# A change to a kernel

A Trainium2 kernel in raw Bass. Each change is traced through the code before it is run; then its result is given, and at the end why.

## The inputs

From the reference program:

~~~python
D_MODEL = 1024
BATCH = 1
SEQ = 1024
DEPTH = 1
DEC_BATCH = 8
DEC_SEQ = 4
PAST_LEN = 2048
PAGE_SIZE = 128
HEAD_DIM = 64
A_HEADS = 8
A_WIDTH = A_HEADS * HEAD_DIM
B_HEADS = 8
B_KV_HEADS = 2
B_GROUP = B_HEADS // B_KV_HEADS
B_WIDTH = B_HEADS * HEAD_DIM
B_KV_WIDTH = B_KV_HEADS * HEAD_DIM
MIX_WIDTH = A_WIDTH + B_WIDTH
DECAY_LORA = 64
ICLR_LORA = 64
GATE_LORA = 128
SHIFT_W = 3 * A_WIDTH + DECAY_LORA + ICLR_LORA + GATE_LORA
IN_W = SHIFT_W + B_WIDTH + 2 * B_KV_WIDTH
WINDOW = 128
ATTN_BLOCK = 128
N_GROUPS = 4
EXPERTS_PER_GROUP = 4
N_EXPERTS = N_GROUPS * EXPERTS_PER_GROUP
TOP_K_INNER = 2
EXPERT_FF = 512
MOE_BLOCK = 128
RMS_EPS = 1e-6
LNX_EPS = 64e-5
DECAY_OFFSET = 0.5
kernel_name = "hymba_rwkv7_swa_sink_hiermoe_step"
~~~

## The kernel

This version passes the check below. Parts that the changes do not touch are left out, as marked.

~~~python
import numpy as np
import concourse.bass as bass
from concourse import mybir
from contextlib import ExitStack
F32 = mybir.dt.float32
I32 = mybir.dt.int32
U8 = mybir.dt.uint8
ALU = mybir.AluOpType
ACT = mybir.ActivationFunctionType
AX = mybir.AxisListType
P = 128
D = 1024
KB = D // P
SEQ = 1024
DB, DT = 8, 4
NS = DB * DT
TOK = SEQ + NS
HD = 64
# ... lines 19 to 21 left out
GRP = BH // BKV
# ... lines 23 to 26 left out
NE = NG * EPG
FF = 512
HP = AH // 2
NT = SEQ // P
W = 1 + SEQ + DB * (DT + 1)
W1 = W - 1
G3 = [(0, 355), (355, 355), (710, 355)]
# ... lines 34 to 40 stand in the diff
NC = SEQ // CH
NB_ = 2
JB = NT // NB_
DECAY = float(np.exp(-0.5))
# ... lines 45 to 48 left out
ORDER = [KK_, VV_, 0, 1, 2, 3, LORA] + [f(hp) for hp in range(HP) for f in (K_, V_, R_)] + [GD]
THIRDS = [(0, 0), (1, 0), (0, 1), (1, 1), (0, 2), (1, 2)] + [(n, g) for n in range(2, 20) for g in range(3)]
ARENA = 20 * W + KB * W + HP * W1 + 15504
# ... lines 52 to 54 left out
kvs_ok cache_in bias_in level_in level_ok sc_ps sc_ok m_ok e_ok p_norm pt_ps pt_ok ob_ps ob_ok gam_ok gamma_ok
rt_ps rt_act rt_dve r_eye rl_ps rl_ok rc_ps rc_ok rg_ps rg_ok ru_ps ru_ok rx_ps rx_ok rxt_ps rxt_ok rm_ps rm_ok
rra_ps re_ok rs_ps rs_ok ryl_ps ryl_ok rsc_ps rsb_ok ryy_ps ry_ok sf_ps sf_ok
sa_pe sa_act sa_dve r_dve r_act r_pe
# ... lines 59 to 66 stand in the diff
    head_ones = (i[:, None] // HD == i[None, :] // HD) * 1.0
    strict = (i[:, None] < i[None, :]) * 1.0
    r, k = i % CH, np.arange(CH)
    m64 = np.concatenate([r[:, None] < k[None, :], r[:, None] <= k[None, :]], axis=1) * 1.0
    eye64 = np.tile(np.eye(HD), (2, 1))
    ones = np.ones((P, P))
# ... lines 73 to 79 stand in the diff
        low = (k[:, None] // (2 * m) == k[None, :] // (2 * m)) & (k[:, None] % (2 * m) >= m) & (k[None, :] % (2 * m) < m)
        levels += [np.tile(low, (2, 1)), np.tile(low.T, (2, 1))]
    level = np.concatenate(levels, axis=1).astype(np.float32)
    slopes = 2.0 ** (-8.0 * np.arange(1, BH + 1) / BH)
    j = np.arange(2 * P)
# ... lines 85 to 88 left out
    j = np.arange(WIN)
    dist = t[:, None] + WIN - j[None, :]
    old = np.where(dist < WIN, dist, -1)
    jb, jt = np.arange(NS) // DT, np.arange(NS) % DT
    new = np.where((b[:, None] == jb) & (jt[None, :] <= t[:, None]), t[:, None] - jt[None, :], -1)
    dist = np.concatenate([old, new], axis=1)
# ... lines 95 to 102 stand in the diff
    ctx = ExitStack()
    with ctx:
        def sem(name):
            return ctx.enter_context(nc.semaphore(name))
        def sb(name, shape, dt=F32):
            return ctx.enter_context(nc.sbuf_tensor(name, shape, dt))
        table = sb("table", [P, sum(TABLE_W.values())])
        at, T = 0, {}
# ... lines 111 to 113 left out
        ident = T["ident"]
# ... lines 115 to 121 left out
        stat = sb("stat", [P, 64])
# ... lines 123 to 129 left out
        def part(at, n):
            assert at + n <= ARENA, (at, n)
            return arena[:, at:at + n]
# ... lines 133 to 208 left out
        NTT = NT + 1
        MX = pT[:, 0:8, 1:1 + TOK]
        X20 = 8 * W
        X2 = part(X20, NTT * D).rearrange("p (t d) -> p t d", t=NTT)
# ... lines 213 to 218 left out
        h2 = part(VM0, 2 * D).rearrange("p (s d) -> p s d", s=2)
        sqj2 = part(F0 + 8192 + D, D)
        h2T = part(VM0 + 2 * D, 2 * D).rearrange("p (s b t) -> p s b t", s=2, b=KB)
        gffn = part(F0 + 8192, D)
        wr20 = part(F0 + 8192 + 2 * D, KB * 20).rearrange("p (b n) -> p b n", b=KB)
        rbias = part(F0 + 8192 + 2 * D + 160, 20)
# ... lines 225 to 232 stand in the diff
        R0 += 2 * CAP
# ... lines 234 to 249 stand in the diff
        eup = [ew[:, n * 12288 + 4096:n * 12288 + 8192].rearrange("p (b f) -> p b f", b=KB) for n in range(2)]
        edown = [ew[:, n * 12288 + 8192:(n + 1) * 12288].rearrange("p (b d) -> p b d", b=FF // P) for n in range(2)]
        XB = CAP - P
        xgA = part(0, 2 * D).rearrange("p (s d) -> p s d", s=2)
        xgB = part(2 * D, 2 * D).rearrange("p (s d) -> p s d", s=2)[0:XB]
        xgT = part(4 * D, 2 * KB * CAP).rearrange("p (s b c) -> p s b c", s=2, b=KB)
        eact = part(4 * D + 2 * KB * CAP, 2 * 4 * CAP).rearrange("p (s f c) -> p s f c", s=2, f=4)
        assert 4 * D + 2 * KB * CAP + 10 * CAP <= X20
        egl = part(4 * D + 2 * KB * CAP + 8 * CAP, 2 * CAP).rearrange("p (s c) -> p s c", s=2)
        Y0 = E0 + 24576
        eyA = part(Y0, 2 * D).rearrange("p (s d) -> p s d", s=2)
        assert Y0 + 2 * D <= F0 + 8192 + 2 * D + 180
# ... lines 262 to 269 stand in the diff
        s = {n: sem(n) for n in SEMS.split()}
        block = ctx.enter_context(nc.Block())
        def last_third(n):
            return n + 4 if n < 2 else 3 * n + 2
        def w_total(n):
# ... lines 275 to 280 stand in the diff
            if i < NT:
                return ap[:, :, 1 + i * P:1 + (i + 1) * P]
            return ap[:, :, 1 + SEQ:W].rearrange("p b (q t) -> p b q t", t=DT + 1)[:, :, :, 1:]
        def row(h):
            return slice(h % 2 * HD, (h % 2 + 1) * HD)
# ... lines 286 to 301 left out
        def alone(eng):
            eng.nop().then_inc(s["passed"], 1)
        @block.sync
        def _(sp):
            sp.dma_start(table[:, :], i["c_table"]).then_inc(s["consts"], 16)
            def load_x(t):
                if t >= 4:
                    sp.wait_ge(s["hT_ps"], 2 * (t - 3))
                src = i["x_prompt"][0, t * P:(t + 1) * P, :] if t < NT else i["x_sample"].rearrange("b t d -> (b t) d")
                sp.dma_start(xt[0:toks(t), t % 4, :], src).then_inc(s[f"x{t % 4}"], 16)
# ... lines 312 to 314 left out
            for n, k in zip(VECS, VEC_ROWS):
                dst = vecs_rows[at:at + k, :]
                src = i[n]
                if n == "r_k":
                    src = src[0].rearrange("(a b) d -> a (b d)", b=2)
                elif n == "attn_norm_g":
                    src = src[0].rearrange("(kv g d) -> g kv d", kv=2, g=GRP)
                    dst = dst.rearrange("g (kv d) -> g kv d", kv=2)
                else:
                    src = src[0].rearrange("(a b) -> a b", b=P)
                sp.dma_start(dst, src).then_inc(s["vecs_in"], 16)
                at += k
            def load_w(n):
                if n >= 3:
                    sp.wait_ge(s["p_ps"], last_third(n - 3) + 1)
                pos = ORDER[n]
                dst = wr[:, n % 3]
                src = i["w_in"][0].rearrange("(b p) c -> p b c", p=P)
                if Q_ <= pos < Q_ + GRP:
                    for kv in range(BKV):
                        c = SHIFT_W + HD * (kv * GRP + pos - Q_)
                        sp.dma_start(dst[:, :, kv * HD:(kv + 1) * HD], src[:, :, c:c + HD]).then_inc(s[f"w{n % 3}"], 16)
                else:
                    c = SRC_BLOCK[pos] * P
                    sp.dma_start(dst, src[:, :, c:c + P]).then_inc(s[f"w{n % 3}"], 16)
# ... lines 340 to 351 left out
            for dst, src in ((kc, "cache_win_k"), (vc, "cache_win_v")):
                sp.dma_start(dst, i[src][0].rearrange("b k v d -> k b (v d)")).then_inc(s["cache_in"], 16)
# ... lines 354 to 356 left out
            sp.dma_start(sinkb, i["attn_sink"].to_broadcast([P, BH])).then_inc(s["bias_in"], 16)
            for kv in range(BKV):
                sp.dma_start(sinks[:, kv:kv + 1], sink[kv * GRP:(kv + 1) * GRP][:, None, None].to_broadcast([GRP, NS, 1])).then_inc(s["bias_in"], 16)
# ... lines 360 to 363 left out
            sp.dma_start(o["cache_win_v_prompt"][0, 0].rearrange("t v d -> t (v d)"), vtok[:, NT - 1, :]).then_inc(s["win_out"], 16)
            for n, (dst, src) in enumerate((("cache_win_k_sample", "cache_win_k"), ("cache_win_v_sample", "cache_win_v"))):
                flat = lambda ap: ap[0].rearrange("b t v d -> b t (v d)")
                sp.dma_start(flat(o[dst])[:, 0:WIN - DT, :], flat(i[src])[:, DT:, :]).then_inc(s["win_out"], 16)
                sp.dma_start(flat(o[dst])[:, WIN - DT:, :], kvnew[:, n * P:(n + 1) * P]).then_inc(s["win_out"], 16)
# ... lines 369 to 414 left out
            sp.dma_start(X2[:, 0:NT, :], i["x_prompt"][0].rearrange("(t p) d -> p t d", p=P)).then_inc(s["x2_in"], 16)
            sp.dma_start(X2[0:NS, NT, :], i["x_sample"].rearrange("b t d -> (b t) d")).then_inc(s["x2_in"], 16)
            sp.dma_start(gffn, i["norm_ffn_g"].to_broadcast([P, D])).then_inc(s["g_in"], 16)
            sp.dma_start(gfin, i["norm_final_g"][None, :].to_broadcast([P, D])).then_inc(s["g_in"], 16)
            sp.dma_start(wr20[:, :, 0:NG], i["w_route_group"][0].rearrange("(b p) n -> p b n", p=P)).then_inc(s["g_in"], 16)
            sp.dma_start(wr20[:, :, NG:NG + NE], i["w_route_expert"][0].rearrange("(b p) n -> p b n", p=P)).then_inc(s["g_in"], 16)
            sp.dma_start(rbias[:, 0:NG], i["b_route_group"].to_broadcast([P, NG])).then_inc(s["g_in"], 16)
            sp.dma_start(rbias[:, NG:NG + NE], i["b_route_expert"].to_broadcast([P, NE])).then_inc(s["g_in"], 16)
# ... lines 423 to 436 stand in the diff
            rounds = sp.value_load(nround[0:1, 0:1], min_val=1, max_val=ROUNDS)
            with sp.Fori(0, ROUNDS) as r:
                with sp.If(rounds > r):
# ... lines 440 to 442 left out
                    with sp.Fori(1, NE // 2) as q:
                        for a in range(2):
                            sp.wait_ge(s["ya_ps"], 3 * (NE * r + 2 * q + a) - 3)
# ... lines 446 to 457 stand in the diff
        G512 = [(0, 512), (512, 512), (1024, NS)]
        def y_of(hp, n):
            return YT[hp][:, n * 512:(n + 1) * 512] if n < 2 else yS[:, hp, :]
# ... lines 461 to 466 left out
        def _(pe):
# ... lines 468 to 470 left out
            pe.transpose(ps[:, 7, 0:nv], vecs_rows[:, :], ident[0:nv, 0:nv]).then_inc(s["vec_ps"], 1)
# ... lines 472 to 503 left out
            def lora(hp):
                c = slice(hp * P, (hp + 1) * P)
                if hp == 0:
# ... lines 507 to 510 left out
                    pe.wait_ge(s["ob_ok"], NT)
# ... lines 512 to 705 left out
            def product(b, bank, lhs, rhs):
                for h in range(2 * JB):
                    for e in range(2):
                        last = pe.matmul(ps[row(e), 4 * b + bank, h * CH:(h + 1) * CH], lhs(e, h), rhs(e, h), start=True, stop=True)
                return last
# ... lines 711 to 898 left out
            pe.matmul(ps[:, 7, NTT * NE:2 * NTT * NE], T["ones"], rt_["OHs"], start=True, stop=True).then_inc(s["r_pe"], 1)
            def turn(g, a, first):
                pe.wait_ge(s[f"xg{a}"], 16 * g + (32 - 16 * a))
                for j in range(2):
                    if not first:
                        pe.wait_ge(s["xa_ok"], 2 * g + (j - 1))
                    for k in range(4):
                        last = pe.transpose(ps[:, j, k * P:(k + 1) * P], xgA[:, a, (4 * j + k) * P:(4 * j + k + 1) * P], ident)
                    last.then_inc(s["xa_ps"], 1)
                if not first:
                    pe.wait_ge(s["xb_ok"], g)
# ... lines 910 to 912 left out
                last.then_inc(s["xb_ps"], 1)
            def gate_up(g, a, first):
                pe.wait_ge(s["xa_ok"], 2 * g + 2)
                pe.wait_ge(s["xb_ok"], g + 1)
                pe.wait_ge(s[f"w{a}"], WBASE[a] + 24 * g + (48 - 24 * a))
                for f in range(4):
                    if not (first and f < 2):
                        pe.wait_ge(s["ac_ok"], 4 * g + (f - 1))
# ... lines 921 to 924 left out
                    last.then_inc(s["gu_ps"], 1)
            def down(g, a, first):
                pe.wait_ge(s["ac_ok"], 4 * g + 4)
                for n in range(2):
                    if not first:
                        if n == 0:
                            pe.wait_ge(s["yo_act"], g)
                        else:
                            pe.wait_ge(s["yo_dve"], 2 * g)
                    for k in range(4):
                        last = pe.matmul(ps[:, 5 + n, :], eact[:, a, k, 0:P], edown[a][:, k, n * 512:(n + 1) * 512], start=(k == 0), stop=(k == 3))
                    last.then_inc(s["ya_ps"], 1)
                for k in range(4):
                    for j in range(TQ):
                        last = pe.matmul(ps[j * XB:(j + 1) * XB, 7, 0:TD], eact[:, a, k, P:CAP], edown[a][:, k, j * TD:(j + 1) * TD],
                                         start=(k == 0), stop=(k == 3), tile_position=(0, j * XB))
                last.then_inc(s["ya_ps"], 1)
            pe.wait_ge(s["n_rounds"], 1)
            rounds = pe.value_load(nround[0:1, 0:1], min_val=1, max_val=ROUNDS)
            with pe.Fori(0, ROUNDS) as r:
# ... lines 945 to 953 stand in the diff
                    gate_up(g0, 0, True)
                    turn(g0 + 1, 1, False)
                    down(g0, 0, True)
                    gate_up(g0 + 1, 1, False)
                    with pe.Fori(1, NE // 2) as q:
# ... lines 959 to 966 left out
                    pe.wait_ge(s["round_done"], r + 1)
                    alone(pe)
        @block.scalar
        def _(act):
            def norm(t):
                n = toks(t)
                act.wait_ge(s[f"x{t % 4}"], 16 * (t // 4 + 1))
                act.activation(sqj[0:n, :], xt[0:n, t % 4, :], ACT.Square, accum_out=stat[0:n, t:t + 1]).then_inc(s["sumsq"], 1)
                act.wait_ge(s["ms_ok"], t + 1)
                act.activation(stat[0:n, 20 + t:21 + t], stat[0:n, 10 + t:11 + t], ACT.Sqrt).then_inc(s["std_ok"], 1)
            def evict(q):
                n, g = THIRDS[q]
                a, m = G3[g]
                pos = ORDER[n]
# ... lines 981 to 984 left out
                act.copy(pT[:, pos, a:a + m], ps[:, q % 2, 0:m]).then_inc(s["p_ok"], 1)
                if n >= 6 and g == 2:
                    act.wait_ge(s["p_ok"], q + 1)
                    c = SRC_BLOCK[pos]
                    act.copy(pT[:, pos, 1 + SEQ:W:DT + 1], shT[:, c * DB:(c + 1) * DB]).then_inc(s["prev_ok"], 1)
# ... lines 990 to 1002 left out
            def square(hp):
                act.wait_ge(s["mixed"], 2 + 3 * hp)
                act.activation(tD, pT[:, K_(hp), 1:W], ACT.Square, scale=V["k_k"][:, hp:hp + 1]).then_inc(s["kk_sq"], 1)
            def exps(hp):
# ... lines 1007 to 1010 left out
                act.activation(PINV[hp], tE[:, 0:SEQ], ACT.Exp, scale=DECAY).then_inc(s["exps"], 1)
                act.activation(tA[:, 0:SEQ], tA[:, 0:SEQ], ACT.Exp, scale=-DECAY).then_inc(s["exps"], 1)
                act.activation(tE[:, 0:SEQ], tE[:, 0:SEQ], ACT.Exp, scale=-DECAY).then_inc(s["exps"], 1)
                act.activation(raw_sample(tA), raw_sample(tA), ACT.Exp, scale=-DECAY).then_inc(s["exps"], 1)
            def root(hp):
# ... lines 1016 to 1018 left out
                act.activation(tD, tD, ACT.Exp, scale=-0.5).then_inc(s["kk_std"], 1)
# ... lines 1020 to 1122 left out
            for hp in range(HP):
# ... lines 1124 to 1138 left out
                for b in range(NB_):
                    m = 2 * hp + b
                    act.wait_ge(s["rg_ps"], m + 1)
                    act.copy(ZG[:, b, :, :, HD:], ps[:, 4 * b + 3, :].rearrange("p (u j c) -> p u j c", u=2, j=JB)).then_inc(s["rg_ok"], 1)
                for lv in range(1, LV):
                    for b in range(NB_):
                        act.wait_ge(s["ru_ps"], nth(hp, b, lv, LV - 1))
                        act.copy(U[:, b].rearrange("p h t -> p (h t)"), ps[:, 4 * b, :]).then_inc(s["ru_ok"], 1)
                for b in range(NB_):
                    m = 2 * hp + b
                    for u in range(2):
                        act.wait_ge(s["rm_ps"], 2 * m + u + 1)
                        act.copy(M[:, b, u].rearrange("p j c -> p (j c)"), ps[:, 4 * b + u, :]).then_inc(s["rm_ok"], 1)
                for b in range(NB_):
                    m = 2 * hp + b
                    act.wait_ge(s["ryl_ps"], m + 1)
                    act.copy(by_chunk(YT[hp], b), ps[:, 4 * b + 2:4 * b + 4, 0:JB * CH].rearrange("p e (j t) -> p e j t", j=JB)).then_inc(s["ryl_ok"], 1)
            act.wait_ge(s["sf_ps"], 1)
            act.copy(Sout, ps[0:HD, 6, :]).then_inc(s["sf_ok"], 1)
# ... lines 1158 to 1162 left out
            act.copy(shout2, ps[0:1 + DB, 7, 0:2 * P]).then_inc(s["ptail_ok"], 1)
# ... lines 1164 to 1169 left out
            act.activation(gms[:, 0:TOK], gms[:, 0:TOK], ACT.Exp, scale=-0.5).then_inc(s["f_std"], 1)
            act.wait_ge(s["ys_ps"], 1)
            act.copy(yS[:, :, :], ps[:, 6, 0:HP * NS].rearrange("p (h t) -> p h t", h=HP)).then_inc(s["ys_ok"], 1)
            for hp in range(HP):
# ... lines 1174 to 1177 left out
                act.activation(gsq[:, SEQ:TOK], yS[:, hp, :], ACT.Square).then_inc(s["f_sq"], 1)
# ... lines 1179 to 1187 left out
                act.activation(grs[:, 0:TOK], grs[:, 0:TOK], ACT.Exp, scale=-0.5).then_inc(s["f_std"], 1)
            for t in range(NTT):
# ... lines 1190 to 1193 left out
                act.activation(sqj2[0:n, :], X2[0:n, t, :], ACT.Square, accum_out=stat[0:n, t:t + 1]).then_inc(s["sumsq"], 1)
                act.wait_ge(s["sumsq"], NTT + t + 1)
                act.activation(stat[0:n, 10 + t:11 + t], stat[0:n, t:t + 1], ACT.Sqrt, scale=1.0 / D, bias=eps[0:n, 0:1]).then_inc(s["std_ok"], 1)
                for j in range(2):
# ... lines 1198 to 1200 left out
                    act.copy(h2T[:, t % 2, 4 * j:4 * j + 4, 0:n], ps[:, 4 + j, 0:4 * n].rearrange("p (k c) -> p k c", k=4)).then_inc(s["hT_ok"], 1)
            act.wait_ge(s["r_dve"], 1)
            act.activation(rt_["gb"], rt_["ga"], ACT.Exp).then_inc(s["r_act"], 1)
            act.wait_ge(s["r_dve"], 2)
            act.activation(rt_["m2"], rt_["m2"], ACT.Exp).then_inc(s["r_act"], 1)
            def turned(g, a):
                for j in range(2):
                    act.wait_ge(s["xa_ps"], 2 * g + (j + 1))
                    act.copy(xgT[:, a, 4 * j:4 * j + 4, 0:P], ps[:, j, :].rearrange("p (k c) -> p k c", k=4)).then_inc(s["xa_ok"], 1)
            def silu(g, a, first):
                for f in range(4):
                    act.wait_ge(s["gu_ps"], 4 * g + (f + 1))
# ... lines 1213 to 1259 stand in the diff
        @block.vector
        def _(dve):
            chain = [0]
            def link(ins):
                chain[0] += 1
                ins.then_inc(s["dve"], 1)
                dve.wait_ge(s["dve"], chain[0])
            def mix(pos, tmp):
                c = SRC_BLOCK[pos]
                block = pT[:, pos, 1:W]
                dve.tensor_copy(tails[:, c, :], pT[:, pos, SEQ:W:DT + 1]).then_inc(s["tails_ok"], 1)
                link(dve.tensor_tensor(tmp, pT[:, pos, 0:W1], block, ALU.subtract))
                return dve.scalar_tensor_tensor(block, tmp, V["mu_shift"][:, c:c + 1], block, ALU.mult, ALU.add)
            def x_scale(t):
                n = toks(t)
                dve.wait_ge(s["sumsq"], t + 1)
                dve.tensor_scalar(stat[0:n, 10 + t:11 + t], stat[0:n, t:t + 1], 1.0 / D, RMS_EPS, ALU.mult, ALU.add).then_inc(s["ms_ok"], 1)
                dve.wait_ge(s["std_ok"], t + 1)
                link(dve.reciprocal(stat[0:n, 30 + t:31 + t], stat[0:n, 20 + t:21 + t]))
                dve.tensor_scalar(xt[0:n, t % 4, :], xt[0:n, t % 4, :], stat[0:n, 30 + t:31 + t], None, ALU.mult).then_inc(s["h_ok"], 1)
            def x_turned(t):
# ... lines 1281 to 1283 left out
                for j in range(2):
                    dve.wait_ge(s["hT_ps"], 2 * t + j + 1)
                    g = V["norm_mix_g"][:, 4 * j:4 * j + 4]
                    src = ps[:, 2 + 2 * (t % 2) + j, 0:4 * n].rearrange("p (k c) -> p k c", k=4)
                    dst = cols(hT[:, 4 * j:4 * j + 4, :], t)
                    if t < NT:
                        dve.tensor_tensor(dst, src, g[:, :, None].to_broadcast([P, 4, n]), ALU.mult).then_inc(s["hT_ok"], 1)
# ... lines 1291 to 1311 left out
                    last = dve.tensor_tensor_scan(tE[:, c * P:(c + 1) * P], T["ones"], tA[:, c * P:(c + 1) * P], 0.0, ALU.mult, ALU.add)
# ... lines 1313 to 1352 left out
            def a_masked(u):
# ... lines 1354 to 1359 left out
                src = ps[:, 2:4, :].rearrange("p b (g k) -> p (b g) k", g=2)
# ... lines 1361 to 1410 left out
            m64 = T["m64"][:, None, :].to_broadcast([P, JB, P])
# ... lines 1412 to 1417 left out
            def r_masked(hp, b):
# ... lines 1419 to 1421 left out
                for u in range(2):
                    src = ps[:, 4 * b + u, :].rearrange("p (j c) -> p j c", j=JB)
# ... lines 1424 to 1443 left out
            def r_reads(hp):
# ... lines 1445 to 1447 left out
                for e in range(2):
                    src = ps[:, 3 + 4 * e, :].rearrange("p (j t) -> p j t", j=NT)
                    last = dve.tensor_tensor(y[:, e, 1 - e:], y[:, e, 1 - e:], src[:, 1 - e:], ALU.add)
                last.then_inc(s["ry_ok"], 1)
            def r_outer(hp, b):
                m = 2 * hp + b
                dve.wait_ge(s["rra_ps"], m + 1)
                src = ps[:, 4 * b + 2:4 * b + 4, :].rearrange("p e (a j t) -> p a e j t", a=2, j=JB)
                r = by_chunk(r_of(hp), b)
                dve.tensor_tensor(r, src[:, 0], r, ALU.add).then_inc(s["re_ok"], 1)
                dve.tensor_tensor(by_chunk(z_of(hp), b), src[:, 1], T["eye64"][:, None, None, :].to_broadcast([P, 2, JB, HD]), ALU.add).then_inc(s["re_ok"], 1)
            def r_states(hp, b):
# ... lines 1460 to 1462 left out
                dve.tensor_tensor(by_chunk(NBT[hp], b), ps[:, 4 * b:4 * b + 2, 0:JB * CH].rearrange("p e (j t) -> p e j t", j=JB),
                                  g[:, :, :, None].to_broadcast([P, 2, JB, HD]), ALU.mult).then_inc(s["rs_ok"], 1)
# ... lines 1465 to 1497 left out
            dve.memset(eps[:, 1:2], LNX_EPS).then_inc(s["eps_ok"], 1)
            dve.wait_ge(s["f_std"], 1)
            for g in range(GRP):
                dve.scalar_tensor_tensor(MX[:, g, 0:SEQ], MX[:, g, 0:SEQ], V["attn_norm_g"][:, g:g + 1], gms[:, 0:SEQ], ALU.mult, ALU.mult)\
                   .then_inc(s["f_mx"], 1)
                dve.scalar_tensor_tensor(MX[:, g, SEQ:TOK], qs[:, g * NS:(g + 1) * NS], V["attn_norm_g"][:, g:g + 1],
                                         gms[:, SEQ:TOK], ALU.mult, ALU.mult).then_inc(s["f_mx"], 1)
            for hp in range(HP):
                dve.wait_ge(s["f_mean"], hp + 1)
                dve.tensor_tensor(YT[hp], YT[hp], ps[:, 0:2, :].rearrange("p b c -> p (b c)"), ALU.subtract)
                dve.tensor_tensor(yS[:, hp, :], yS[:, hp, :], ps[:, 2, 0:NS], ALU.subtract).then_inc(s["f_yc"], 1)
# ... lines 1509 to 1511 left out
                dst, dsts = MX[:, 4 + hp, 0:SEQ], MX[:, 4 + hp, SEQ:TOK]
# ... lines 1513 to 1517 left out
                dve.tensor_tensor(dst, dst, ps[:, 6:8, :].rearrange("p b c -> p (b c)"), ALU.mult).then_inc(s["f_mx"], 1)
                dve.tensor_tensor(dsts, dsts, ps[:, 5, NS:2 * NS], ALU.mult).then_inc(s["f_mx"], 1)
            dve.wait_ge(s["x2_in"], 32)
            for t in range(NTT):
                n = toks(t)
                dve.wait_ge(s["g_ps"], t + 1)
                dve.tensor_tensor(X2[0:n, t, :], X2[0:n, t, :], ps[0:n, 2 * (t % 2):2 * (t % 2) + 2, :].rearrange("p b c -> p (b c)"), ALU.add)\
                   .then_inc(s["g_x2"], 1)
                dve.wait_ge(s["g_x2"], t + 1)
                dve.wait_ge(s["std_ok"], NTT + t + 1)
                if t == 0:
# ... lines 1529 to 1535 stand in the diff
            by = lambda n, k: X[n].rearrange("p (t k) -> p t k", k=k)
            wide = lambda ap, k: ap[:, :, None].to_broadcast([P, NTT, k])
            lg = by("lg", 20)
            first4 = T["iota"][:, 0:4][:, None, :].to_broadcast([P, NTT, 4])
            def first_max(src, top, out, tmp):
                link(dve.tensor_tensor(tmp, src, wide(top, 4), ALU.is_equal))
                link(dve.scalar_tensor_tensor(out, first4, -4.0, tmp, ALU.add, ALU.mult))
                link(dve.tensor_reduce(X["den"], out, AX.X, ALU.min))
                link(dve.tensor_tensor(out, out, wide(X["den"], 4), ALU.is_equal))
# ... lines 1545 to 1549 left out
            dve.tensor_tensor(by("ga", 4), lg[:, :, 0:NG], wide(X["m"], 4), ALU.subtract).then_inc(s["r_dve"], 1)
# ... lines 1551 to 1556 left out
            link(dve.tensor_reduce(X["m1"], leg, AX.X, ALU.max))
            first_max(leg, X["m1"], oh1, oh2)
            link(dve.scalar_tensor_tensor(leg, oh1, -1e30, leg, ALU.mult, ALU.add))
            link(dve.tensor_reduce(X["m2"], leg, AX.X, ALU.max))
            dve.wait_ge(s["r_act"], 1)
            first_max(leg, X["m2"], oh2, by("ga", 4))
            dve.tensor_tensor(X["m2"], X["m2"], X["m1"], ALU.subtract).then_inc(s["r_dve"], 1)
            link(dve.tensor_reduce(X["gw"], by("gb", 4), AX.X, ALU.add))
            for name, oh in (("OH1", oh1), ("OH2", oh2)):
                O = X[name].rearrange("p (t g j) -> p t g j", t=NTT, g=NG)
                link(dve.tensor_tensor(O, by("ohg", 4)[:, :, :, None].to_broadcast([P, NTT, NG, EPG]),
                                       oh[:, :, None, :].to_broadcast([P, NTT, NG, EPG]), ALU.mult))
                link(dve.tensor_tensor(by(name, NE), by(name, NE), wide(T["valid"], NE), ALU.mult))
            dve.tensor_tensor(X["OHs"], X["OH1"], X["OH2"], ALU.add).then_inc(s["r_dve"], 1)
            dve.wait_ge(s["r_act"], 2)
            link(dve.tensor_scalar(X["den"], X["m2"], 1.0, None, ALU.add))
# ... lines 1573 to 1578 stand in the diff
            rank, tot = by("rank", NE), by("tot", NE)
            link(dve.memset(X["cnt"], 0.0))
            for t in range(NTT):
                link(dve.tensor_tensor(rank[:, t, :], rank[:, t, :], X["cnt"], ALU.add))
                link(dve.tensor_tensor(X["cnt"], X["cnt"], tot[:, t, :], ALU.add))
            for k, name in enumerate(("OH1", "OH2")):
# ... lines 1585 to 1595 stand in the diff
                link(dve.tensor_tensor(X["nr"], X["nr"], X["cmp"], ALU.add))
            dve.tensor_copy(nround[:, :], X["nr"]).then_inc(s["n_rounds"], 1)
            def turned(g, a):
                dve.wait_ge(s["xb_ps"], g + 1)
                dve.tensor_copy(xgT[:, a, :, P:CAP], ps[:, 2, 0:KB * XB].rearrange("p (k c) -> p k c", k=KB)).then_inc(s["xb_ok"], 1)
            def product(g, a):
# ... lines 1602 to 1614 stand in the diff
                with dve.If(rounds > r):
                    steps = [0]
                    def again(ins):
                        steps[0] += 1
                        ins.then_inc(s["dve_r"], 1)
                        dve.wait_ge(s["dve_r"], STEPS * r + steps[0])
                    for m in range(2 * NTT):
                        if m >= 2:
                            dve.wait_ge(s["hot_ps"], 2 * NTT * r + m - 1)
                        dve.tensor_scalar(hot[:, m % 2, :], T["iota"], X["rk"][:, m:m + 1], None, ALU.is_equal).then_inc(s["hot"], 1)
# ... lines 1625 to 1667 stand in the diff
        def _(pool):
            pool.memset(hT[:, :, 0:1], 0.0)
            pool.memset(hT[:, :, 1 + SEQ:W:DT + 1], 0.0).then_inc(s["pad_zero"], 1)
            pool.wait_ge(s["level_in"], 16)
# ... lines 1672 to 1679 left out
            def link(ins):
                chain[0] += 1
                ins.then_inc(s["pool"], 1)
                pool.wait_ge(s["pool"], chain[0])
# ... lines 1684 to 1692 left out
            for t in range(DT):
# ... lines 1694 to 1699 left out
                for vh in range(2):
                    q = slice(vh * HD, (vh + 1) * HD)
                    v = svv[q, t, 5, vh * (HD // 2):(vh + 1) * (HD // 2)]
                    last = pool.tensor_tensor(stm[q], svv[q, t, 2, :][:, None, :].to_broadcast([HD, HD // 2, HD]), v[:, :, None].to_broadcast([HD, HD // 2, HD]), ALU.mult)
                link(last)
                link(pool.tensor_tensor(sst, sst, stm, ALU.add))
# ... lines 1706 to 1715 stand in the diff
                with pool.If(rounds > r):
                    pool.wait_ge(s["i_ok"], r + 1)
                    for e in range(NE):
                        if e >= 2:
                            pool.wait_ge(s["xb_ps"], NE * r + (e - 1))
# ... lines 1721 to 1735 stand in the diff
    import concourse.bacc as bacc
    from concourse.bass_utils import run_bass_kernel_spmd
    nc = bacc.Bacc("TRN2", target_bir_lowering=False, num_devices=1)
    arrays, ins, outs = {}, {}, {}
    for name, a in {**inputs, **constants()}.items():
        a = np.ascontiguousarray(a)
        arrays[f"in_{name}"] = a
        ins[name] = nc.dram_tensor(f"in_{name}", a.shape, mybir.dt.from_np(a.dtype), kind="ExternalInput").ap()
# ... lines 1744 to 1755 left out
~~~

## The check

Each version is built for the chip and then run in the instruction-level simulator with its race detector on. The run must end, and the outputs must be finite and agree with the reference within bounds. A version can fail by a data race, a semaphore race, a deadlock, NaN or inf, wrong values, a read of memory that it has not written, or a refusal by the build. The simulator fills memory that was never written with NaN and refuses most reads of bytes that still belong to an earlier tile. The race detector takes semaphore waits and drains, with what follows from them, as order. Queue order serves between TensorE's matmuls and transposes, except in the row-tile case below; on another engine it does not order a compute instruction's write after an earlier compute instruction's read, whatever the distance. It also counts as data races, when nothing orders them, two engines on one PSUM bank and 32-partition quadrant, reads included; two matmuls from different row tiles of one tiling mode into one bank and quadrant; and two Pool instructions in which different Q7 cores both read or both write the same 16 partitions, the cores being counted from each operand's start partition. A wait on an engine's compute instruction covers its earlier compute instructions. Most reads of SBUF or PSUM bytes last written under another tensor's name are refused, padding included.

## Change 1, to the kernel above

~~~diff
--- before.py
+++ after.py
@@ -34,7 +34,6 @@
 G3B = [(0, 355), (355, 355), (710, 354)]
 NTT = NT + 1
 CAP = 160
-SLOTS = NE * CAP
 ROUNDS = -(-TOK // CAP)
 LV = 6
 CH = 64
@@ -59,8 +58,8 @@
 sv_out sv_in st_in pool sr_ok sy_out sy_in st_out ys_ps ys_ok
 eps_ok f_mean f_yc f_sq f_var f_ln f_std f_gate f_mx wo_in x2_in g_in g_ps g_x2 g_lg
 h2o0 h2o1 hot hot_ps i_ok n_rounds
-xa_ps xa_ok xb_ps xb_ok gu_ps sl_ok ac_ok ya_ps yo_act yo_dve yst0 yst1 round_done rows_done passed pos_ok dve_r xg0 xg1
-c0 c1 fin """
+xa_ps xa_ok xb_ps xb_ok gu_ps sl_ok ac_ok ya_ps yo_act yo_dve yst0 yst1 round_done passed s_ok dve_r xg0 xg1
+xl0 xl1 xl2 xl3 fin """
 def constants():
     i = np.arange(P)
     ident = np.eye(P)
@@ -73,7 +72,7 @@
     iota = np.tile(np.arange(CAP), (P, 1))
     tile_ = np.arange(NT + 1)
     tokid = i[:, None] + P * tile_[None, :]
-    table = np.concatenate([ident, head_ones, head_ones / HD, strict, m64, eye64, ones, iota, tokid, tokid < TOK], axis=1)
+    table = np.concatenate([ident, head_ones, head_ones / HD, strict, m64, eye64, ones, iota, tokid, tokid < TOK, -(TOK + i[:, None]), -4 * (TOK + P + i[:, None] % 32), i[:, None] // 32], axis=1)
     levels = []
     for lv in range(LV):
         m = 1 << lv
@@ -95,8 +94,8 @@
     sbias = np.stack([np.where(dist >= 0, -slopes[kv * GRP + g][:, None] * dist, -1e30) for kv in range(BKV)], axis=1)
     return {"c_table": table.astype(np.float32), "c_level": level, "c_bias": bias.astype(np.float32),
             "c_sbias": sbias.astype(np.float32)}
-TABLE = ["ident", "head_ones", "head_mean", "strict", "m64", "eye64", "ones", "iota", "tokid", "valid"]
-TABLE_W = dict(ident=P, head_ones=P, head_mean=P, strict=P, m64=P, eye64=HD, ones=P, iota=CAP, tokid=NT + 1, valid=NT + 1)
+TABLE = ["ident", "head_ones", "head_mean", "strict", "m64", "eye64", "ones", "iota", "tokid", "valid", "spareA", "spareB", "quarter"]
+TABLE_W = dict(ident=P, head_ones=P, head_mean=P, strict=P, m64=P, eye64=HD, ones=P, iota=CAP, tokid=NT + 1, valid=NT + 1, spareA=1, spareB=1, quarter=1)
 VECS = ["norm_mix_g", "mu_shift", "w_decay0", "w_iclr0", "k_k", "k_a", "r_k", "lnx_g", "lnx_b", "attn_norm_g"]
 VEC_ROWS = [8, 14, 4, 4, 4, 4, 4, 4, 4, 4]
 def program(nc, i, o):
@@ -225,8 +224,8 @@
         R0 = F0 + 8192 + 2 * D + 180
         rt_ = {}
         for n, k in (("lg", 180), ("ga", 36), ("gb", 36), ("ohg", 36), ("prod", 144), ("leg", 36), ("oh1", 36), ("oh2", 36), ("OH1", 144), ("OH2", 144),
-                     ("OHs", 144), ("tot", 144), ("rank", 144), ("cnt", 16), ("ei", 18), ("rk", 18), ("ov", 18), ("pos", 18), ("m", 9), ("gw", 9), ("m1", 9), ("m2", 9),
-                     ("den", 9), ("mc", 1), ("nr", 1), ("cmp", 1), ("OHT", 288)):
+                     ("OHs", 144), ("tot", 144), ("rank", 144), ("cnt", 16), ("rk", 18), ("m", 9), ("gw", 9), ("m1", 9), ("m2", 9),
+                     ("den", 9), ("mc", 1), ("nr", 1), ("cmp", 1), ("t16", 16), ("u16", 16)):
             rt_[n] = part(R0, k)
             R0 += k
         hot = part(R0, 2 * CAP).rearrange("p (s r) -> p s r", s=2)
@@ -234,16 +233,16 @@
         gfin = part(R0, D)
         R0 += D
         assert R0 + 2 * D <= ARENA, R0
-        posi = sb("posi", [P, 2, NTT], I32)
         idxA = sb("idxA", [P, NE], I32)
         idxB = sb("idxB", [P, NE], I32)
         nround = sb("nround", [P, 1], I32)
         wts2 = sb("wts2", [P, 2, NTT])
-        wtr = sb("wtr", [P, 2, NTT])
-        STEPS = 4 + 2 * NTT
+        rowA = sb("rowA", [P, NE], I32)
+        rowB = sb("rowB", [P, NE], I32)
+        STEPS = 7
         eps = sb("eps", [P, 2])
         h2_dram = nc.dram_tensor("h2_dram", [TOK, D], F32).ap()
-        y_dram = nc.dram_tensor("y_dram", [SLOTS, D], F32).ap()
+        x_dram = nc.dram_tensor("x_dram", [TOK + CAP, D], F32).ap()
         E0 = X20 + NTT * D
         ew = part(E0, 2 * 3 * 4096)
         egate = [ew[:, n * 12288:n * 12288 + 4096].rearrange("p (b f) -> p b f", b=KB) for n in range(2)]
@@ -262,8 +261,14 @@
         TQ = P // XB
         TD = D // TQ
         eyB = part(R0, 2 * TD).rearrange("p (s d) -> p s d", s=2)
-        cy = part(E0, NTT * 2 * D).rearrange("p (t k d) -> p t k d", t=NTT, k=2)
-        y_slots = y_dram.rearrange("(e c) d -> e c d", c=CAP)
+        R0 += 2 * TD
+        OHX = part(R0, 2 * NTT * 3 * NE).rearrange("p (m a e) -> p m a e", m=2 * NTT, a=3)
+        R0 += 2 * NTT * 3 * NE
+        wA = part(R0, NE)
+        wB = part(R0 + NE, NE)
+        assert R0 + 2 * NE <= ARENA
+        yo = part(E0, NTT * D).rearrange("p (t d) -> p t d", t=NTT)
+        x_quarters = x_dram.rearrange("r (j c) -> (r j) c", j=TQ)
         ps = ctx.enter_context(nc.psum_tensor("ps", [P, 8, 512], F32))
         def smp_src(hp):
             return [tD, tC, pT[:, K_(hp), 1:W], tA, pT[:, R_(hp), 1:W], v_of(hp)]
@@ -275,6 +280,7 @@
             return sum(32 if Q_ <= ORDER[v] < Q_ + GRP else 16 for v in range(n % 3, n + 1, 3))
         UNIT_AT = {38 + 4 * k // 3: k for k in range(NU + 4)}
         LORA_AT, KK_AT, BONUS_AT = ([2 * q + 1 for q in at] for at in ((31, 37, 43, 50), (33, 39, 45, 52), (36, 42, 49, 58)))
+        XL = [(0, 1), (1, 3), (3, 6), (6, NT)]
         def toks(i):
             return P if i < NT else NS
         def cols(ap, i):
@@ -423,14 +429,15 @@
             for t in range(NTT):
                 sp.wait_ge(s["h_ok"], NTT + t + 1)
                 sp.dma_start(h2_dram[t * P:t * P + toks(t), :], h2[0:toks(t), t % 2, :]).then_inc(s[f"h2o{t % 2}"], 16)
+                sp.dma_start(x_dram[t * P:t * P + toks(t), :], X2[0:toks(t), t, :]).then_inc(s[f"h2o{t % 2}"], 16)
             def load_expert(e, a):
                 for dst, name in ((egate, "w_exp_gate"), (eup, "w_exp_up"), (edown, "w_exp_down")):
                     sp.dma_start(dst[a], i[name][0, e].rearrange("(b p) f -> p b f", p=P)).then_inc(s[f"w{a}"], 16)
             sp.wait_ge(s["g_lg"], NTT)
             sp.wait_ge(s["hT_ps"], 4 * NTT)
             sp.wait_ge(s["h_ok"], 2 * NTT)
-            sp.wait_ge(s["h2o0"], 16 * 5)
-            sp.wait_ge(s["h2o1"], 16 * 4)
+            sp.wait_ge(s["h2o0"], 32 * 5)
+            sp.wait_ge(s["h2o1"], 32 * 4)
             for a in range(2):
                 load_expert(a, a)
             sp.wait_ge(s["n_rounds"], 1)
@@ -446,12 +453,16 @@
                             load_expert(2 * q + a, a)
                     sp.wait_ge(s["round_done"], r + 1)
                     alone(sp)
+            x_rows = x_dram[0:SEQ].rearrange("(t p) d -> p t d", p=P)
+            for n, (a, b) in enumerate(XL):
+                sp.dma_start(X2[:, a:b, :], x_rows[:, a:b]).then_inc(s[f"xl{n}"], 16)
+            sp.dma_start(X2[0:NS, NT, :], x_dram[SEQ:TOK]).then_inc(s["xl3"], 16)
             for t in range(NTT):
                 sp.wait_ge(s["fin"], t + 1)
                 dst = o["y_prompt"][0, t * P:(t + 1) * P, :] if t < NT else o["y_sample"].rearrange("b t d -> (b t) d")
-                sp.dma_start(dst, cy[0:toks(t), t, 0, :]).then_inc(s[f"h2o{t % 2}"], 16)
-            sp.wait_ge(s["h2o0"], 2 * 16 * 5)
-            sp.wait_ge(s["h2o1"], 2 * 16 * 4)
+                sp.dma_start(dst, yo[0:toks(t), t, :]).then_inc(s[f"h2o{t % 2}"], 16)
+            sp.wait_ge(s["h2o0"], 48 * 5)
+            sp.wait_ge(s["h2o1"], 48 * 4)
             sp.wait_ge(s["win_out"], 16 * 6)
             sp.wait_ge(s["sh_out"], 32)
             sp.wait_ge(s["st_out"], 32)
@@ -945,9 +956,12 @@
                 with pe.If(rounds > r):
                     for m in range(2 * NTT):
                         pe.wait_ge(s["hot"], 2 * NTT * r + m + 1)
-                        rhs = rt_["OHT"][:, m * NE:(m + 1) * NE]
-                        pe.matmul(ps[:, 7, 0:NE], hot[:, m % 2, 0:P], rhs, start=(m == 0), stop=(m == 2 * NTT - 1))
-                        pe.matmul(ps[0:XB, 6, 0:NE], hot[:, m % 2, P:CAP], rhs, start=(m == 0), stop=(m == 2 * NTT - 1)).then_inc(s["hot_ps"], 1)
+                        rhs = OHX[:, m].rearrange("p a e -> p (a e)")
+                        pe.matmul(ps[:, 7, 0:3 * NE], hot[:, m % 2, 0:P], rhs, start=(m == 0), stop=(m == 2 * NTT - 1))
+                        for j in range(TQ):
+                            last = pe.matmul(ps[j * XB:(j + 1) * XB, 6, 0:3 * NE], hot[:, m % 2, P:CAP], rhs,
+                                             start=(m == 0), stop=(m == 2 * NTT - 1), tile_position=(0, j * XB))
+                        last.then_inc(s["hot_ps"], 1)
                     pe.wait_ge(s["i_ok"], r + 1)
                     g0 = NE * r
                     turn(g0, 0, True)
@@ -1213,47 +1227,31 @@
                     if not (first and f < 2):
                         act.wait_ge(s["ac_ok"], 4 * g + (f - 1))
                     act.activation(egl[:, f % 2, :], ps[:, 3 + f % 2, 0:CAP], ACT.Silu).then_inc(s["sl_ok"], 1)
-            def rows_out(g, a, early):
+            def rows_out(g, e, early):
                 if not early:
-                    act.wait_ge(s[f"yst{a}"], 16 * g)
+                    act.wait_ge(s[f"yst{e % 2}"], 16 * g)
                 act.wait_ge(s["ya_ps"], 3 * g + 1)
-                act.copy(eyA[:, a, 0:512], ps[:, 5, :]).then_inc(s["yo_act"], 1)
-            def store(g, e, a):
-                act.wait_ge(s["yo_act"], g + 1)
-                act.wait_ge(s["yo_dve"], 2 * g + 2)
-                act.dma_start(y_slots[e, 0:P, :], eyA[:, a, :]).then_inc(s[f"yst{a}"], 16)
-                act.dma_start(y_slots[e, P:CAP, :].rearrange("r (j c) -> j r c", j=TQ), eyB[:, a, :]).then_inc(s[f"yst{a}"], 16)
+                act.activation(eyA[:, e % 2, 0:512], ps[:, 5, :], ACT.Copy, scale=wA[:, e:e + 1]).then_inc(s["yo_act"], 1)
             act.nop().then_inc(s["yst1"], 16)
             act.wait_ge(s["n_rounds"], 1)
             rounds = act.value_load(nround[0:1, 0:1], min_val=1, max_val=ROUNDS)
             with act.Fori(0, ROUNDS) as r:
                 with act.If(rounds > r):
                     g0 = NE * r
-                    turned(g0, 0)
-                    silu(g0, 0, True)
-                    turned(g0 + 1, 1)
-                    rows_out(g0, 0, True)
-                    silu(g0 + 1, 1, False)
-                    store(g0, 0, 0)
-                    with act.Fori(1, NE // 2) as q:
-                        g = NE * r + 2 * q
-                        turned(g, 0)
-                        rows_out(g - 1, 1, False)
-                        silu(g, 0, False)
-                        store(g - 1, 2 * q - 1, 1)
-                        turned(g + 1, 1)
-                        rows_out(g, 0, False)
-                        silu(g + 1, 1, False)
-                        store(g, 2 * q, 0)
-                    rows_out(g0 + (NE - 1), 1, False)
-                    store(g0 + (NE - 1), NE - 1, 1)
-                    act.wait_ge(s["yst0"], 16 * NE * (r + 1))
-                    act.wait_ge(s["yst1"], 16 * NE * (r + 1) + 16)
-                    act.nop().then_inc(s["rows_done"], 1)
+                    for e in range(NE):
+                        turned(g0 + e, e % 2)
+                        if e:
+                            rows_out(g0 + e - 1, e - 1, e == 1)
+                        silu(g0 + e, e % 2, e == 0)
+                    rows_out(g0 + NE - 1, NE - 1, False)
                     act.wait_ge(s["round_done"], r + 1)
                     alone(act)
+            act.activation(stat[:, 40:41], eps[:, 0:1], ACT.Sqrt)
             for t in range(NTT):
                 n = toks(t)
+                for k, (a, b) in enumerate(XL):
+                    if t == a:
+                        act.wait_ge(s[f"xl{k}"], 16 + 16 * (k == 3))
                 act.activation(sqj2[0:n, :], X2[0:n, t, :], ACT.Square, accum_out=stat[0:n, t:t + 1]).then_inc(s["sumsq"], 1)
                 act.wait_ge(s["sumsq"], 2 * NTT + t + 1)
                 act.activation(stat[0:n, 10 + t:11 + t], stat[0:n, t:t + 1], ACT.Sqrt, scale=1.0 / D, bias=eps[0:n, 0:1]).then_inc(s["std_ok"], 1)
@@ -1529,7 +1527,7 @@
                     dve.wait_ge(s["g_in"], 16 * 6)
                 if t >= 2:
                     dve.wait_ge(s["hT_ps"], 2 * NTT + 2 * (t - 1))
-                    dve.wait_ge(s[f"h2o{t % 2}"], 16 * (t // 2))
+                    dve.wait_ge(s[f"h2o{t % 2}"], 32 * (t // 2))
                 link(dve.reciprocal(stat[0:n, 20 + t:21 + t], stat[0:n, 10 + t:11 + t]))
                 dve.scalar_tensor_tensor(h2[0:n, t % 2, :], X2[0:n, t, :], stat[0:n, 20 + t:21 + t], gffn[0:n, :], ALU.mult, ALU.mult).then_inc(s["h_ok"], 1)
             X = rt_
@@ -1573,6 +1571,11 @@
             link(dve.tensor_tensor(X["den"], X["den"], X["gw"], ALU.mult))
             link(dve.reciprocal(wts2[:, 0, :], X["den"]))
             link(dve.tensor_tensor(wts2[:, 1, :], wts2[:, 0, :], X["m2"], ALU.mult))
+            for k, name in enumerate(("OH1", "OH2")):
+                ks = slice(k * NTT, (k + 1) * NTT)
+                dve.tensor_tensor(OHX[:, ks, 0], by(name, NE), wide(T["tokid"], NE), ALU.mult)
+                dve.tensor_copy(OHX[:, ks, 1], by(name, NE))
+                link(dve.tensor_tensor(OHX[:, ks, 2], by(name, NE), wide(wts2[:, k, :], NE), ALU.mult))
             dve.wait_ge(s["r_pe"], 1)
             link(dve.tensor_copy(X["rank"], ps[:, 7, 0:NTT * NE]))
             link(dve.tensor_copy(X["tot"], ps[:, 7, NTT * NE:2 * NTT * NE]))
@@ -1585,11 +1588,7 @@
                 ks = slice(k * NTT, (k + 1) * NTT)
                 link(dve.tensor_tensor(by("prod", NE), by(name, NE), rank, ALU.mult))
                 link(dve.tensor_reduce(X["rk"][:, ks], by("prod", NE), AX.X, ALU.add))
-                link(dve.tensor_tensor(by("prod", NE), by(name, NE), T["iota"][:, 0:NE][:, None, :].to_broadcast([P, NTT, NE]), ALU.mult))
-                link(dve.tensor_reduce(X["ei"][:, ks], by("prod", NE), AX.X, ALU.add))
-                link(dve.tensor_tensor(X["OHT"][:, k * NTT * NE:(k + 1) * NTT * NE].rearrange("p (t e) -> p t e", e=NE), by(name, NE), wide(T["tokid"], NE), ALU.mult))
             link(dve.tensor_reduce(X["mc"], X["cnt"], AX.X, ALU.max))
-            link(dve.tensor_scalar(X["ei"], X["ei"], float(CAP), None, ALU.mult))
             link(dve.memset(X["nr"], 1.0))
             for j in range(1, ROUNDS):
                 link(dve.tensor_scalar(X["cmp"], X["mc"], float(CAP * j), None, ALU.is_gt))
@@ -1602,13 +1601,13 @@
                 for f in range(4):
                     dve.wait_ge(s["sl_ok"], 4 * g + (f + 1))
                     dve.tensor_tensor(eact[:, a, f, :], egl[:, f % 2, :], ps[:, 3 + f % 2, CAP:2 * CAP], ALU.mult).then_inc(s["ac_ok"], 1)
-            def rows_out(g, a, early):
+            def rows_out(g, e, early):
                 if not early:
-                    dve.wait_ge(s[f"yst{a}"], 16 * g)
+                    dve.wait_ge(s[f"yst{e % 2}"], 16 * g)
                 dve.wait_ge(s["ya_ps"], 3 * g + 2)
-                dve.tensor_copy(eyA[:, a, 512:], ps[:, 6, :]).then_inc(s["yo_dve"], 1)
+                dve.tensor_scalar(eyA[:, e % 2, 512:], ps[:, 6, :], wA[:, e:e + 1], None, ALU.mult).then_inc(s["yo_dve"], 1)
                 dve.wait_ge(s["ya_ps"], 3 * g + 3)
-                dve.tensor_copy(eyB[:, a, :], ps[:, 7, 0:TD]).then_inc(s["yo_dve"], 1)
+                dve.tensor_scalar(eyB[:, e % 2, :], ps[:, 7, 0:TD], wB[:, e:e + 1], None, ALU.mult).then_inc(s["yo_dve"], 1)
             dve.wait_ge(s["n_rounds"], 1)
             rounds = dve.value_load(nround[0:1, 0:1], min_val=1, max_val=ROUNDS)
             with dve.Fori(0, ROUNDS) as r:
@@ -1625,43 +1624,33 @@
                     dve.wait_ge(s["hot_ps"], 2 * NTT * r + 2 * NTT)
                     dve.tensor_copy(idxA[:, :], ps[:, 7, 0:NE])
                     dve.tensor_copy(idxB[0:XB, :], ps[0:XB, 6, 0:NE]).then_inc(s["i_ok"], 1)
-                    again(dve.tensor_scalar(X["ov"], X["rk"], float(CAP), None, ALU.is_lt))
-                    again(dve.scalar_tensor_tensor(X["ov"], X["rk"], 0.0, X["ov"], ALU.is_ge, ALU.mult))
-                    again(dve.tensor_tensor(X["pos"], X["ei"], X["rk"], ALU.add))
-                    again(dve.tensor_tensor(X["pos"], X["pos"], X["ov"], ALU.mult))
-                    dve.tensor_copy(posi.rearrange("p k t -> p (k t)"), X["pos"]).then_inc(s["pos_ok"], 1)
-                    dve.tensor_tensor(wtr.rearrange("p k t -> p (k t)"), wts2.rearrange("p k t -> p (k t)"), X["ov"], ALU.mult)
+                    dve.tensor_copy(wA, ps[:, 7, 2 * NE:3 * NE])
+                    dve.tensor_copy(wB, ps[:, 6, 2 * NE:3 * NE])
+                    again(dve.tensor_scalar(X["t16"], ps[:, 7, NE:2 * NE], -1.0, T["spareA"], ALU.add, ALU.mult))
+                    again(dve.tensor_tensor(X["t16"], ps[:, 7, 0:NE], X["t16"], ALU.add))
+                    dve.tensor_copy(rowA[:, :], X["t16"])
+                    again(dve.tensor_scalar(X["u16"], ps[:, 6, NE:2 * NE], -1.0, T["spareB"], ALU.add, ALU.mult))
+                    again(dve.scalar_tensor_tensor(X["u16"], ps[:, 6, 0:NE], float(TQ), X["u16"], ALU.mult, ALU.add))
+                    again(dve.tensor_scalar(X["u16"], X["u16"], T["quarter"], None, ALU.add))
+                    again(dve.tensor_copy(rowB[:, :], X["u16"]))
+                    dve.nop().then_inc(s["s_ok"], 1)
                     dve.wait_ge(s["hot"], 2 * NTT * r + 2 * NTT)
-                    dve.tensor_scalar(X["rk"], X["rk"], float(-CAP), None, ALU.add)
+                    again(dve.tensor_scalar(X["rk"], X["rk"], float(-CAP), None, ALU.add))
                     g0 = NE * r
-                    turned(g0, 0)
-                    product(g0, 0)
-                    turned(g0 + 1, 1)
-                    rows_out(g0, 0, True)
-                    product(g0 + 1, 1)
-                    with dve.Fori(1, NE // 2) as q:
-                        g = NE * r + 2 * q
-                        turned(g, 0)
-                        rows_out(g - 1, 1, False)
-                        product(g, 0)
-                        turned(g + 1, 1)
-                        rows_out(g, 0, False)
-                        product(g + 1, 1)
-                    rows_out(g0 + (NE - 1), 1, False)
-                    for t in range(NTT):
-                        n = toks(t)
-                        dve.wait_ge(s[f"c{t % 2}"], 32 * (NTT // 2 + 1 - t % 2) * r + 32 * (t // 2 + 1))
-                        again(dve.scalar_tensor_tensor(X2[0:n, t, :], cy[0:n, t, 0, :], wtr[0:n, 0, t:t + 1], X2[0:n, t, :], ALU.mult, ALU.add))
-                        again(dve.scalar_tensor_tensor(X2[0:n, t, :], cy[0:n, t, 1, :], wtr[0:n, 1, t:t + 1], X2[0:n, t, :], ALU.mult, ALU.add))
+                    for e in range(NE):
+                        turned(g0 + e, e % 2)
+                        if e:
+                            rows_out(g0 + e - 1, e - 1, e == 1)
+                        product(g0 + e, e % 2)
+                    rows_out(g0 + NE - 1, NE - 1, False)
                     assert steps[0] == STEPS
-                    dve.nop().then_inc(s["round_done"], 1)
                     dve.wait_ge(s["round_done"], r + 1)
                     alone(dve)
             def final(t):
                 n = toks(t)
                 dve.wait_ge(s["std_ok"], 2 * NTT + t + 1)
                 link(dve.reciprocal(stat[0:n, 20 + t:21 + t], stat[0:n, 10 + t:11 + t]))
-                dve.scalar_tensor_tensor(cy[0:n, t, 0, :], X2[0:n, t, :], stat[0:n, 20 + t:21 + t], gfin[0:n, :], ALU.mult, ALU.mult).then_inc(s["fin"], 1)
+                dve.scalar_tensor_tensor(yo[0:n, t, :], X2[0:n, t, :], stat[0:n, 20 + t:21 + t], gfin[0:n, :], ALU.mult, ALU.mult).then_inc(s["fin"], 1)
             for t in range(NTT):
                 final(t)
         @block.gpsimd
@@ -1706,10 +1695,18 @@
                 link(pool.tensor_tensor(stm, sst, row(4), ALU.mult))
                 sum_keys(sy[:, t, :, None])
             pool.nop().then_inc(s["sr_ok"], 1)
+            def scatter(g, e):
+                pool.wait_ge(s["yo_act"], g + 1)
+                pool.wait_ge(s["yo_dve"], 2 * g + 2)
+                pool.wait_ge(s[f"yst{1 - e % 2}"], 16 * g + 16 * (e % 2 == 0))
+                alone(pool)
+                for dst, src, rows in ((x_dram, eyA, rowA), (x_quarters, eyB, rowB)):
+                    pool.indirect_dma_start(dst, bass.IndirectOffsetOnAxis(rows[:, e:e + 1], 0), src[:, e % 2, :], None,
+                                            compute_op=ALU.add).then_inc(s[f"yst{e % 2}"], 16)
             def gather(dst, src, idx):
                 return pool.indirect_dma_start(dst, None, src, bass.IndirectOffsetOnAxis(idx, 0))
-            pool.wait_ge(s["h2o0"], 16 * 5)
-            pool.wait_ge(s["h2o1"], 16 * 4)
+            pool.wait_ge(s["h2o0"], 32 * 5)
+            pool.wait_ge(s["h2o1"], 32 * 4)
             pool.wait_ge(s["n_rounds"], 1)
             rounds = pool.value_load(nround[0:1, 0:1], min_val=1, max_val=ROUNDS)
             with pool.Fori(0, ROUNDS) as r:
@@ -1721,15 +1718,15 @@
                         alone(pool)
                         gather(xgA[:, e % 2, :], h2_dram, idxA[:, e:e + 1]).then_inc(s[f"xg{e % 2}"], 16)
                         gather(xgB[:, e % 2, :], h2_dram, idxB[0:XB, e:e + 1]).then_inc(s[f"xg{e % 2}"], 16)
-                    pool.wait_ge(s["pos_ok"], r + 1)
-                    pool.wait_ge(s["rows_done"], r + 1)
-                    for t in range(NTT):
-                        n = toks(t)
-                        if t >= 2:
-                            pool.wait_ge(s[f"c{t % 2}"], 32 * (NTT // 2 + 1 - t % 2) * r + 32 * (t // 2))
-                        alone(pool)
-                        for k in range(2):
-                            gather(cy[0:n, t, k, :], y_dram, posi[0:n, k, t:t + 1]).then_inc(s[f"c{t % 2}"], 16)
+                        if e == 2:
+                            pool.wait_ge(s["s_ok"], r + 1)
+                        if e >= 3:
+                            scatter(NE * r + e - 3, e - 3)
+                    for e in range(NE - 3, NE):
+                        scatter(NE * r + e, e)
+                    pool.wait_ge(s["yst0"], 16 * NE * (r + 1))
+                    pool.wait_ge(s["yst1"], 16 * NE * (r + 1) + 16)
+                    pool.nop().then_inc(s["round_done"], 1)
                     pool.wait_ge(s["round_done"], r + 1)
                     alone(pool)
 def kernel(**inputs):
~~~

### Trace

1. Hunks in order.
- `SLOTS` goes. Semaphores `rows_done`, `pos_ok`, `c0`, `c1` go; `s_ok` and `xl0..xl3` come.
- The table gains `spareA`, `spareB`, `quarter`, one column each.
- Routing scratch drops `ei`, `ov`, `pos`, `OHT` and gains `t16`, `u16`. `posi` and `wtr` become `rowA` and `rowB`; `STEPS` is 7. `y_dram` becomes `x_dram` [TOK + CAP, D].
- `OHX`, `wA`, `wB`, `yo`, `x_quarters` are added; `cy` goes.
- SP stores X2 to `x_dram` beside h2 (h2o counts double), reloads X2 at the end, and stores `yo`.
- PE: the hot matmuls are 48 columns wide; bank 6 gets four column tiles.
- ACT and DVE scale rows by `wA`/`wB`; their expert loops are unrolled; the combine goes.
- DVE builds `OHX`, `rowA`, `rowB`.
- Pool scatters with accumulate into `x_dram`, and now raises `round_done`.

2. Space. Scratch loses 18+18+18+288 = 342 floats and gains 32, so R0 drops by 310. The kept line `assert R0 + 2 * D <= ARENA` leaves 2048 floats. After it come eyB 2·256 = 512, OHX 18·48 = 864 and wA/wB 32, which is 1408. That fits. `yo` takes 9216 floats over `ew`, which is read last before `round_done`.

3. Do the row indices stay in range and unique? A spare slot has count 0, so (0 − 1)·(−(1056+i)) = 1056+i, at most 1183. A used slot gives (1 − 1)·… = 0 plus the token. For B, spare = 4·(1184 + i%32) + quarter, at most 4·1215+3 = 4863, below 4·1216 = 4864. Within one DMA, quarters and partitions give distinct rows. A repeated index would lose additions, and there is none. A and B of one expert hold different ranks and different spare rows, so they are disjoint.

4. PSUM in the hot phase. XB = 32 and TQ = 4, so bank 6 is written at partitions 0, 32, 64 and 96, four column tiles in different quadrants. Each has its own start flag at m = 0, and zero regions are per bank and quadrant, so none clears another's bits. `wB` reads `ps[:, 6, 32:48]`, written on all 128 partitions.

5. DVE now reads banks 6 and 7 after `i_ok` has been raised. Can PE overwrite them? After `i_ok` PE runs `turn` (0, 1, 2), `gate_up` (3, 4), then `down`, which touches 5, 6, 7 only after `ac_ok >= 4 * g + 4`. Those increments sit on DVE products behind the reads. The same chain orders `wA` before ACT's first `rows_out`.

6. DVE chain. `again` occurs at t16 twice, u16 three times, rowB once and rk once: 7 = STEPS. `rowA` is an unmarked copy, but the rowB step waited on before `dve.nop().then_inc(s["s_ok"], 1)` is later on the same engine and covers it. Pool waits `s_ok` at e = 2, before the first scatter at e = 3. Each instruction takes at most one PSUM tensor input, and the pointer scalars are [P, 1]. These are legal.

7. What did the stores leave in `x_dram`? SP writes rows 0 to 1055 only, and Pool waits `h2o0` 32·5 and `h2o1` 32·4, which cover them. The spare rows 1056 to 1215 have no writer: every line naming this new tensor is printed. An accumulate reads its destination, so spare rows start as unwritten memory. The reload takes `x_dram[0:SEQ]` and `x_dram[SEQ:TOK]`, so no output sees them. Whether the simulator rejects such a read inside a DMA is not settled by the code; it stays a risk.

8. Order between scatters. Each adds 32 to `yst{e % 2}`; `act.nop()` gives yst1 a 16 start. The guard is `pool.wait_ge(s[f"yst{1 - e % 2}"], 16 * g + 16 * (e % 2 == 0))`.
- g = 0: yst1 ≥ 16, met by the start value.
- g = 1: yst0 ≥ 16. Scatter 0 completes at yst0 = 32.
- g = 2: yst1 ≥ 48; scatter 1 completes at 16 + 32 = 48. Exact.
- g = 3: yst0 ≥ 48; scatter 2 completes at 64. Short again.
- g = 15: yst0 ≥ 240; scatter 14 completes at 256. Short.
Every odd expert therefore starts with 16 of the previous expert's increments outstanding.

9. Does another wait before scatter 1 close this? It runs in iteration e = 4. `xb_ps >= 3` comes from `turn` of expert 2. `yo_act >= 2` comes from ACT `rows_out` of expert 1, which waits yst1 ≥ 16, met at the start. `yo_dve >= 4` is alike. The first wait for yst0 ≥ 32 is in `rows_out` of expert 2, which scatter 1 does not need. `alone(pool)` is a nop increment and waits for no DMA. Nothing closes it.

10. Do the bytes meet? Scatter 0's B DMA and scatter 1's B DMA both add into spare quarter rows 4·(1184+i)+j wherever both experts leave slot 128+i empty; with 2112 choices over 16 experts the mean is 132 of 160. A token choosing experts 0 and 1 can also lie in B of one and A of the other. The Trainium skill's page "DMA: Bandwidth & Descriptors" says an accumulate reads its destination and writes later with nothing holding the bytes, and that the full completion count is the ordering available; one Pool queue gives none.

11. Remaining counts. `rows_out` for expert 2 needs yst0 ≥ 32 and for expert 3 yst1 ≥ 48, both exact. Round end: yst0 8·32 = 256, yst1 272, both exact. Final h2o: 48·5 and 48·4, three DMAs per tile. X loads: xl3 gets 32, and `16 + 16 * (k == 3)` matches. No cycle appears: scatter e waits on rows of e, and `rows_out` of e+2 waits on scatter e.

12. Weighing. The wait at g = 1, 3, …, 15 is 16 short on every schedule, leaving two accumulating DMAs on `x_dram` unordered. Since either DMA of the pair could supply that 16, a semaphore race report is a lesser possibility. The unwritten spare rows are a second one, affecting no output. The forecast is a data race in DRAM between the scatter of an even expert and that of the next odd one.

Verdict before the run: it fails with a data race (chance of passing: 10 in 100).

### Result

The version failed with a semaphore race.

~~~text
SemaphoreRace: Pool (I-10514) waits for semaphore $243 yst0 >= 16, which can be met by Pool (I-10491) (incremented it to 16) and also by Pool (I-10494) (incremented it to 32): on hardware the wait may pass after either.
~~~

## Why change 1 failed

Another version passed the same check. Against the failing version (the hunks that bear on the fault; 2 others are left out):

~~~diff
--- before.py
+++ after.py
@@ -1227,12 +1227,12 @@
                     if not (first and f < 2):
                         act.wait_ge(s["ac_ok"], 4 * g + (f - 1))
                     act.activation(egl[:, f % 2, :], ps[:, 3 + f % 2, 0:CAP], ACT.Silu).then_inc(s["sl_ok"], 1)
-            def rows_out(g, e, early):
-                if not early:
-                    act.wait_ge(s[f"yst{e % 2}"], 16 * g)
+            def rows_out(r, e):
+                g = NE * r + e
+                if e >= 2:
+                    act.wait_ge(s[f"yst{e % 2}"], 16 * NE * r + 32 * (e // 2))
                 act.wait_ge(s["ya_ps"], 3 * g + 1)
                 act.activation(eyA[:, e % 2, 0:512], ps[:, 5, :], ACT.Copy, scale=wA[:, e:e + 1]).then_inc(s["yo_act"], 1)
-            act.nop().then_inc(s["yst1"], 16)
             act.wait_ge(s["n_rounds"], 1)
             rounds = act.value_load(nround[0:1, 0:1], min_val=1, max_val=ROUNDS)
             with act.Fori(0, ROUNDS) as r:
@@ -1601,9 +1601,10 @@
                 for f in range(4):
                     dve.wait_ge(s["sl_ok"], 4 * g + (f + 1))
                     dve.tensor_tensor(eact[:, a, f, :], egl[:, f % 2, :], ps[:, 3 + f % 2, CAP:2 * CAP], ALU.mult).then_inc(s["ac_ok"], 1)
-            def rows_out(g, e, early):
-                if not early:
-                    dve.wait_ge(s[f"yst{e % 2}"], 16 * g)
+            def rows_out(r, e):
+                g = NE * r + e
+                if e >= 2:
+                    dve.wait_ge(s[f"yst{e % 2}"], 16 * NE * r + 32 * (e // 2))
                 dve.wait_ge(s["ya_ps"], 3 * g + 2)
                 dve.tensor_scalar(eyA[:, e % 2, 512:], ps[:, 6, :], wA[:, e:e + 1], None, ALU.mult).then_inc(s["yo_dve"], 1)
                 dve.wait_ge(s["ya_ps"], 3 * g + 3)
@@ -1695,10 +1696,12 @@
                 link(pool.tensor_tensor(stm, sst, row(4), ALU.mult))
                 sum_keys(sy[:, t, :, None])
             pool.nop().then_inc(s["sr_ok"], 1)
-            def scatter(g, e):
+            def scatter(r, e):
+                g = NE * r + e
                 pool.wait_ge(s["yo_act"], g + 1)
                 pool.wait_ge(s["yo_dve"], 2 * g + 2)
-                pool.wait_ge(s[f"yst{1 - e % 2}"], 16 * g + 16 * (e % 2 == 0))
+                if e:
+                    pool.wait_ge(s[f"yst{1 - e % 2}"], 16 * NE * r + 32 * ((e + 1) // 2))
                 alone(pool)
                 for dst, src, rows in ((x_dram, eyA, rowA), (x_quarters, eyB, rowB)):
                     pool.indirect_dma_start(dst, bass.IndirectOffsetOnAxis(rows[:, e:e + 1], 0), src[:, e % 2, :], None,
@@ -1721,11 +1724,11 @@
                         if e == 2:
                             pool.wait_ge(s["s_ok"], r + 1)
                         if e >= 3:
-                            scatter(NE * r + e - 3, e - 3)
+                            scatter(r, e - 3)
                     for e in range(NE - 3, NE):
-                        scatter(NE * r + e, e)
+                        scatter(r, e)
                     pool.wait_ge(s["yst0"], 16 * NE * (r + 1))
-                    pool.wait_ge(s["yst1"], 16 * NE * (r + 1) + 16)
+                    pool.wait_ge(s["yst1"], 16 * NE * (r + 1))
                     pool.nop().then_inc(s["round_done"], 1)
                     pool.wait_ge(s["round_done"], r + 1)
                     alone(pool)
~~~

The message fits `pool.wait_ge(s[f"yst{1 - e % 2}"], 16 * g + 16 * (e % 2 == 0))` at g = 1, e = 1: yst0 >= 16. Scatter 0 issues two `indirect_dma_start` calls, each followed by `.then_inc(s[f"yst{e % 2}"], 16)`, so yst0 passes 16 and ends at 32. The two Pool instructions named are these: no other printed Pool line of this version increments yst0. The rule behind the message: a wait must not be one that either increment can meet when the increment it did not count is ordered neither after the wait nor after the increments it counted. By count alone the even experts' waits are exact: with the 16 from `act.nop().then_inc(s["yst1"], 16)`, g = 2 asks for 48, and scatter 1's increments would end at 16 + 32 = 48.

The repair waits for `16 * NE * r + 32 * ((e + 1) // 2)`: 32 at e = 1, 32 at e = 2, 64 at e = 3. The start increment is gone, and the `rows_out` waits and the yst1 round end are rebased. This is a cure: both accumulates are complete before the next pair.

A chip can be harmed too (not run). The Trainium skill, in "DMA: Bandwidth & Descriptors", says that on SWDGE all 16 engines each add 1, and when two DMAs in flight share a semaphore, the later one's increments can fill the count before the earlier one has fully landed. It adds that an accumulate in flight can lose another's write. Both choices of a token lie in one group, so experts 0 and 1 can share a token's row.

The trace in hindsight. Steps 8 and 9 held the fault: "g = 1: yst0 ≥ 16. Scatter 0 completes at yst0 = 32", with nothing closing it. The mistake is in step 12, which called the semaphore race "a lesser possibility" and put a data race first. It assumed that the overlap of accumulates would be reported before the wait. The printed `scatter` shows the contrary: the wait for yst0 stands before `alone(pool)` and before the second pair of DMAs, and both increments that can meet it come from two mutually unordered DMAs in one loop. The ambiguity is therefore certain, and here it was met before any byte of scatter 1 moved, while a shared row depends on routing.

The second suspicion, spare rows of `x_dram` that nothing writes before the accumulate, is not touched by any printed hunk of the passing version, so it very likely did not fail this check. Step 10 was narrow: a shared token may also lie in the A parts of both experts.

To carry over. When one buffer's completion becomes two DMAs on one semaphore, recompute every wait on it as 32 per use and ask which increments can meet each threshold. A threshold between the two is a semaphore race when the second increment is ordered neither after the wait nor after the first; here it was met at the wait, before any data race behind it.
